# A change to a kernel

A Trainium2 kernel in Tile. Each change is traced through the code before it is run; then its result is given, and at the end why.

## The inputs

From the reference program:

~~~python
D_MODEL = 1024
BATCH = 1
SEQ = 512
DEPTH = 1
N_META = 16
CHUNK = 128
PAD_FRONT = CHUNK - N_META
D_MIX = D_MODEL
RET_HEADS = 4
RET_DK = D_MIX // 2 // RET_HEADS
RET_DV = D_MIX // 2 // RET_HEADS
MLSTM_HEADS = 4
MLSTM_DH = D_MIX // 2 // MLSTM_HEADS
CONV_K = 5
N_EXPERTS = 16
EC_CAPACITY = 2
D_FF = 128 * ((8 * D_MODEL // 3 + 127) // 128)
ROPE_BASE = 10000.0
EPS = 1e-6
NEG = -1e30
RET_QK = RET_HEADS * RET_DK
RET_V = RET_HEADS * RET_DV
ML_W = MLSTM_HEADS * MLSTM_DH
N_GATES = 4 * MLSTM_HEADS
PROJ_SIZES = (RET_QK, RET_QK, RET_V, RET_V, ML_W, ML_W, ML_W, ML_W, N_GATES)
PROJ_COLS = sum(PROJ_SIZES)
SPLIT_AT = tuple(int(s) for s in np.cumsum(PROJ_SIZES)[:-1])
N_MEM = 256
SSD_D_INNER = D_MODEL
SSD_HEAD_DIM = 64
SSD_HEADS = SSD_D_INNER // SSD_HEAD_DIM
SSD_GROUPS = 4
SSD_HEADS_PER_GROUP = SSD_HEADS // SSD_GROUPS
SSD_STATE = 128
SSD_CONV = 4
SSD_CHUNK = 128
SSD_CONV_DIM = SSD_D_INNER + 2 * SSD_GROUPS * SSD_STATE
DIL_HEADS_PER_GROUP = 4
def setup_inputs(seed=0):
    out = dict(first_inputs(seed))
    for name, value in second_inputs(seed + 1).items():
        if name != "x":
            out[name + "_2"] = value
    return out
def setup_inputs(seed=0):
    import zlib
    import numpy as np
    out = dict(_drawn_inputs(seed))
    spreads = {}
    factors = {'conv_b': 3.337,
     'dil_q_norm_w_2': 6.268,
     'dil_k_norm_w_2': 6.015,
     'mem_norm_w_2': 5.351,
     'mem_q_norm_w_2': 7.268,
     'mem_k_norm_w_2': 5.875,
     'ssd_conv_b_2': 8.0,
     'ssd_d_2': 8.0,
     'ssd_norm_w_2': 5.457,
     'norm_ffn_w_2': 3.942}
    for name, (base, spread) in spreads.items():
        noise = np.random.default_rng([zlib.crc32(name.encode()), seed]).standard_normal(out[name].shape)
        drawn = base * np.exp(spread * noise) if base else spread * noise
        out[name] = jnp.asarray(drawn.astype(out[name].dtype))
    for name, factor in factors.items():
        out[name] = (out[name] * factor).astype(out[name].dtype)
    return out
~~~

## The kernel

This version passes the check below. Parts that the changes do not touch are left out, as marked.

~~~python
import math
from contextlib import ExitStack
import numpy as np
import concourse.bass as bass
import concourse.tile as tile
from concourse import mybir
from concourse.masks import make_identity
F32 = mybir.dt.float32
F32R = mybir.dt.float32r
F16 = mybir.dt.float16
I32 = mybir.dt.int32
U32 = mybir.dt.uint32
AF = mybir.ActivationFunctionType
OP = mybir.AluOpType
AX = mybir.AxisListType
PSUM = bass.MemoryType.PSUM
EPS = 1e-6
P = 128
D = 1024
KD = D // P
NX = 512
NMETA = 16
NT = NX + NMETA
HALF = NT // 2
BIG = 1e30
KEY_TILES = [(0, NMETA)] + [(NMETA + P * i, P) for i in range(4)]
def f(ap):
    return ap.bitcast(F32) if ap.dtype == F32R else ap
class Ctx:
    def __init__(self, tc, es):
        self.tc, self.nc = tc, tc.nc
        nc = self.nc
        cp = es.enter_context(tc.tile_pool(name="consts", bufs=1))
        self.cp = cp
        self.ident = cp.tile([P, P], F32, name="ident")
        make_identity(nc, self.ident)
        self.ones = cp.tile([P, P], F32, name="ones")
        nc.gpsimd.memset(self.ones, 1.0)
        self.eps = cp.tile([P, 1], F32, name="eps")
        nc.gpsimd.memset(self.eps, EPS)
    def mm3(self, out, lhs, rhs, start, stop):
        (ah, al), (bh, bl) = lhs, rhs
        mm = self.nc.tensor.matmul
        mm(out, ah, bh, start=start, stop=False)
        mm(out, ah, bl, start=False, stop=False)
        mm(out, al, bh, start=False, stop=stop)
    def split(self, hi, lo, src, eng=None):
        self.nc.scalar.activation(hi, src, AF.Copy)
        (eng or self.nc.vector).tensor_tensor(lo, src, f(hi), OP.subtract)
    def rsqrt(self, pool, out, ss, n, shape, tag, tag2=None, steps=3):
        nc = self.nc
        a, b = (tag, tag2) if tag2 else (tag + "_v", tag + "_t")
        v = pool.tile(shape, F32, name="rsv", tag=a)
        t = pool.tile(shape, F32, name="rst", tag=b)
        nc.vector.tensor_scalar(v, ss, 1.0 / n, EPS, OP.mult, OP.add)
        nc.vector.tensor_scalar(t.bitcast(I32), v.bitcast(I32), 1, None, OP.logical_shift_right)
        nc.vector.tensor_scalar(out.bitcast(I32), t.bitcast(I32), -1, 0x5f3759df, OP.mult, OP.add)
        for _ in range(steps):
            nc.vector.tensor_tensor(t, out, out, OP.mult)
            nc.vector.scalar_tensor_tensor(t, t, -0.5, v, OP.mult, OP.mult)
            nc.vector.scalar_tensor_tensor(out, t, 1.5, out, OP.add, OP.mult)
def phase1(cx, A, h1_d, h1_keep, after_attention):
    tc, nc = cx.tc, cx.nc
    ident, ones = cx.ident, cx.ones
    es = ExitStack()
    st = Stream(cx, es, "p1", raw=2)
    yp = es.enter_context(tc.tile_pool(name="p1y", bufs=1))
    q_ = {n: yp.tile([P, 4, NT], F32, name=n) for n in ("rq", "mq")}
    eq = ExitStack()
    lp = eq.enter_context(tc.tile_pool(name="p1", bufs=1))
    q_.update({n: lp.tile([P, 4, NT], F32, name=n) for n in ("rk", "mk", "rg", "mo")})
    v_ = {n: lp.tile([P, 5, 512], F32, name=n) for n in ("mv", "rv")}
    rows = {n: lp.tile([P, NT], F32, name="g" + n) for n in ("li", "lf", "E0", "E1", "M0", "M1")}
    gcol = lp.tile([P, KD], F32, name="gcol")
    nc.scalar.dma_start(gcol, A["mix_g"])
    gates_b = lp.tile([8, 2], F32, name="gates_b")
    nc.scalar.dma_start(gates_b, A["b_gates"])
    convw = lp.tile([P, 8, 6], F32, name="convw")
    nc.scalar.dma_start(convw, A["conv"])
    nc.vector.tensor_scalar(convw, convw, 0.5, None, OP.mult)
    lg = lp.tile([P, 8], F32, name="lg")
    nc.scalar.dma_start(lg, A["ret_decay"].to_broadcast([P, 8]))
    gng = lp.tile([P, 8], F32, name="gng")
    nc.scalar.dma_start(gng, A["gn_g"])
    rstd = lp.tile([P, NT], F32, name="rstd")
    rstd_c = lp.tile([P, 5], F32, name="rstd_c")
    cos = lp.tile([P, NT], F32, name="cos")
    sin = lp.tile([P, NT], F32, name="sin")
    uh = lp.tile([P, KD, NT], F32R, name="uh")
    ul = lp.tile([P, KD, NT], F32R, name="ul")
    tp = eq.enter_context(tc.tile_pool(name="p1t", bufs=2))
    psum = eq.enter_context(tc.tile_pool(name="p1ps", bufs=3, space=PSUM))
    def half():
        return psum.tile([P, 512], F32, name="pj", tag="pj")[:, 0:HALF]
    hs = [slice(b * HALF, (b + 1) * HALF) for b in range(2)]
    onecol = lp.tile([P, 8, 8], F32, name="onecol")
# ... lines 97 to 99 left out
    onesd = lp.tile([P, P], F32, name="onesd")
# ... lines 101 to 105 left out
    with ExitStack() as e0:
        sp = e0.enter_context(tc.tile_pool(name="p1s", bufs=2))
        log_sigmoid(cx, sp, lg, lg, [P, 8], ("l0", "l1", "l2"))
        ss = [half(), half()]
        wg = sp.tile([P, KD, P], F32, name="wg", bufs=1)
        for k2 in range(4):
            h = sp.tile([P, 2, NT], F32, name="hT")
# ... lines 113 to 115 left out
            for j in range(2):
# ... lines 117 to 119 left out
                sq = sp.tile([P, NT], F32, name="sq")
# ... lines 121 to 123 left out
        wgh = sp.tile([P, KD, P], F32R, name="wgh", bufs=1)
        wgl = sp.tile([P, KD, P], F32R, name="wgl", bufs=1)
        cx.split(wgh, wgl, wg)
        var = sp.tile([P, NT], F32, name="var", tag="sq")
        for b in range(2):
            nc.vector.tensor_copy(var[:, hs[b]], ss[b])
        cx.rsqrt(sp, rstd, var, D, [P, NT], "sq", "rt")
        pc = half()
        for i, (m0, n) in enumerate(KEY_TILES):
# ... lines 133 to 147 left out
        nc.vector.tensor_scalar(lf, lf, gates_b[:, 1:2], None, OP.add)
        log_sigmoid(cx, sp, lf, lf, [8, NT], ("sq", "rt", "hT"))
    def project(name):
        if name in v_:
            for g in range(2):
                w = st.group(A["w_" + name][g])
                for i, (m0, n) in enumerate(KEY_TILES):
                    ps = psum.tile([P, 512], F32, name="pj", tag="pj")[:, 0:256]
# ... lines 156 to 159 left out
        for c in range(4):
            wh, wl = st.piece(A["w_" + name][c])
            dst = q_[name][:, c]
            a = tp.tile([P, NT + 4], F32, name="a")
            t = tp.tile([P, NT], F32, name="t")
# ... lines 165 to 196 left out
    ap = eq.enter_context(tc.tile_pool(name="p1a", bufs=1))
    wp = eq.enter_context(tc.tile_pool(name="p1w", bufs=5))
    psS = eq.enter_context(tc.tile_pool(name="p1S", bufs=2, space=PSUM))
    psA = eq.enter_context(tc.tile_pool(name="p1A", bufs=3, space=PSUM))
    scale = P ** -0.5
    wmeta = [ap.tile([P, HALF], F32, name=f"wm{i}") for i in range(2)]
    for t in wmeta:
        nc.gpsimd.memset(t, 0.0)
    def bank():
        return psA.tile([P, 512], F32, name="pa", tag="pa")[:, 0:HALF]
    def scores(k, q, i, b):
        m0, n = KEY_TILES[i]
        S = psS.tile([P, 512], F32, name="S", tag="S")[:, 0:HALF]
        nc.tensor.matmul(S[0:n], k[:, m0:m0 + n], q[:, hs[b]], start=True, stop=True)
        return S
    def norms(qn, kn, t0):
        var = rows["li"]
        pv_ = [bank(), bank()]
        for h in range(4):
            for b in range(2):
                pm = psS.tile([P, 512], F32, name="S", tag="S")[:, 0:HALF]
# ... lines 218 to 234 left out
    for d in range(2):
        rev = (lambda t: t[:, ::-1]) if d else (lambda t: t)
        F_, M_ = rows[f"E{d}"][0:8], rows[f"M{d}"][0:8]
        b_ = tp.tile([8, NT], F32, name="b_", tag="a")
# ... lines 239 to 243 left out
        bc = ap.tile([P, 5, 8], F32, name=f"bc{d}")
# ... lines 245 to 251 left out
    for d in range(2):
        m = ap.tile([P, NT], F32, name=f"dm{d}")
# ... lines 254 to 259 left out
    def span(d, i, b):
        m0, n = KEY_TILES[i]
        lo, hi = (0, m0 + n) if d else (m0, NT)
        lo, hi = max(lo, b * HALF), min(hi, (b + 1) * HALF)
        return lo - b * HALF, hi - b * HALF
    for h in range(4):
        for b in range(2):
            o = b * HALF
            mb, md = [], []
            for d in range(2):
                pb = bank()
                nc.tensor.matmul(pb, ident[:, 4 * d + h:4 * d + h + 1].to_broadcast([P, P]), rows[f"M{d}"][:, hs[b]], start=True, stop=True)
                m = wp.tile([P, HALF], F32, name=f"mb{d}", bufs=2)
                nc.scalar.activation(m, pb, AF.Copy)
                g = wp.tile([P, HALF], F32, name=f"md{d}", bufs=1)
# ... lines 275 to 278 left out
            psm = [wp.tile([P, HALF], F32, name=f"psm{d}", bufs=2) for d in range(2)]
# ... lines 280 to 283 left out
            def gather_(d, i, lo, hi, w):
                nc.tensor.matmul(acc[d][:, lo:hi], v_["mv"][:, i, h * P:(h + 1) * P], w[:, lo:hi],
                                 start=i == first[d], stop=i == last[d])
                nc.gpsimd.tensor_tensor(psm[d][:, lo:hi], psm[d][:, lo:hi], w[:, lo:hi], OP.add)
            first = {0: 0, 1: 4}
            last = {0: todo[0][-1], 1: [i for i in (4, 0, 1, 2, 3) if i in todo[1]][-1]}
            for i in (4, 0, 1, 2, 3):
# ... lines 291 to 293 left out
                S = scores(q_["mk"][:, h], q_["mq"][:, h], i, b)
                for d in (1, 0):
# ... lines 296 to 298 left out
                    w = wmeta[d] if i == 0 else wp.tile([P, HALF], F32, name="w")
# ... lines 300 to 314 left out
            for d in range(2):
# ... lines 316 to 318 left out
                pe = psS.tile([P, 512], F32, name="S", tag="S")[:, 0:HALF]
# ... lines 320 to 331 left out
    W = NT + 400
    delta = ap.tile([P, W], F32, name="delta")
    nc.gpsimd.iota(delta, pattern=[[1, W]], base=-400, channel_multiplier=-1, allow_small_or_imprecise_dtypes=True)
    nlg = ap.tile([P, 8], F32, name="nlg")
    nc.vector.tensor_scalar(nlg, lg, -1.0, None, OP.mult)
    for h in range(4):
        dec = wp.tile([P, W], F32, name="dec", bufs=2)
# ... lines 339 to 342 left out
        for b in range(2):
            acc = bank()
            for i, (m0, n) in enumerate(KEY_TILES):
                S = scores(q_["rk"][:, h], q_["rq"][:, h], i, b)
                w = wmeta[b] if i == 0 else wp.tile([P, HALF], F32, name="w")
# ... lines 348 to 361 left out
    op = es.enter_context(tc.tile_pool(name="p1o", bufs=1))
    po = es.enter_context(tc.tile_pool(name="p1po", bufs=7, space=PSUM))
    yh = op.tile([P, 8, NT], F32R, name="yh")
    yl = op.tile([P, 8, NT], F32R, name="yl")
    order = (4, 5, 6, 7, 0, 1, 2, 3)
    for k in order:
        cx.split(yh[:, k], yl[:, k], q_["mq" if k > 3 else "rq"][:, k % 4])
    keep = []
    for i, (m0, n) in enumerate(KEY_TILES):
# ... lines 371 to 373 left out
    for c in range(2):
        acc = [po.tile([P, 512], F32, name="po", tag="po") for _ in KEY_TILES]
        for kp in (2, 3, 0, 1):
            h, l = st.piece(A["w_out"][c, kp])
            for i, (m0, n) in enumerate(KEY_TILES):
                for j in range(2):
# ... lines 380 to 386 left out
    es.close()
def silu_of_double(nc, out, a, t):
    nc.scalar.activation(t, a, AF.Tanh)
    nc.vector.scalar_tensor_tensor(out, t, 1.0, a, OP.add, OP.mult)
def log_sigmoid(cx, pool, out, x, shape, tags):
    nc = cx.nc
    e, u, w = (pool.tile(shape, F32, name="lsg" + t, tag=t) for t in tags)
    nc.scalar.activation(e, x, AF.Abs)
    nc.scalar.activation(e, e, AF.Exp, scale=-1.0)
    nc.vector.tensor_scalar(u, e, 1.0, None, OP.add)
    nc.vector.scalar_tensor_tensor(e, u, -1.0, e, OP.add, OP.subtract)
    nc.vector.reciprocal(w, u)
    nc.vector.tensor_tensor(e, e, w, OP.mult)
    nc.scalar.activation(u, u, AF.Ln)
    nc.vector.tensor_tensor(u, u, e, OP.subtract)
    nc.vector.scalar_tensor_tensor(out, x, 0.0, u, OP.min, OP.subtract)
def chunks(w):
    return np.ascontiguousarray(w.reshape(-1, P, w.shape[1] // P, P).transpose(2, 1, 0, 3))
def columns(w, n):
    return np.ascontiguousarray(w.reshape(-1, 4, P, w.shape[1] // n, n).transpose(3, 0, 2, 1, 4))
def layout1(i):
    c = np.ascontiguousarray
    col = lambda a, n: c(a.reshape(n, P).T)
    o = {}
    h = np.concatenate([i["meta_tokens"], i["x"][0]], axis=0)
    o["hT"] = c(h.T.reshape(KD, P, NT).transpose(1, 0, 2))
    o["x"] = c(i["x"][0])
    o["meta"] = c(i["meta_tokens"])
    o["mix_g"] = col(i["mix_norm_g"][0], KD)
    w = i["w_in"][0]
    names = ("rq", "rk", "rv", "rg", "mq", "mk", "mv", "mo")
    part = {n: w[:, 512 * j:512 * j + 512] for j, n in enumerate(names)}
    for n in names:
        o["w_" + n] = columns(part[n], 256) if n in ("rv", "mv") else chunks(part[n])
    g = np.zeros((D, P), w.dtype)
    g[:, 0:8] = w[:, 4096:4104]
    g[:, 32:40] = w[:, 4104:4112]
    o["w_gates"] = c(g.reshape(KD, P, P).transpose(1, 0, 2))
    o["b_gates"] = c(i["b_gates"][0].reshape(2, 8).T)
    o["conv"] = c(np.concatenate([i["conv_w"][0], i["conv_b"]], axis=0).reshape(6, 8, P).transpose(2, 1, 0))
    o["ret_decay"] = c(i["ret_decay_logit"][0].reshape(1, 8))
    o["gn_g"] = col(np.concatenate([i["ret_gn_g"][0], i["mlstm_gn_g"][0]]), 8)
    o["w_out"] = c(i["w_out"][0].reshape(4, 2, P, 2, 512).transpose(3, 0, 2, 1, 4))
    inv = np.float32(10000.0) ** (-np.arange(64, dtype=np.float32) / np.float32(64))
    ang = np.arange(NT, dtype=np.float32)[None, :] * inv[:, None]
    o["cos"] = c(np.concatenate([np.cos(ang)] * 2).astype(np.float32))
    o["sin"] = c(np.concatenate([-np.sin(ang), np.sin(ang)]).astype(np.float32))
    return o
NE, CAP, DFF = 16, 66, 2816
NJ = DFF // 256
ROUNDS = (CAP + 7) // 8
def router(cx, A, u_d, keep, tok, gat):
    tc, nc = cx.tc, cx.nc
    ident = cx.ident
    with ExitStack() as es:
        rp = es.enter_context(tc.tile_pool(name="rt", bufs=1))
        tp = es.enter_context(tc.tile_pool(name="rt2", bufs=2))
        pt_ = es.enter_context(tc.tile_pool(name="rtp", bufs=2, space=PSUM))
        ps_ = es.enter_context(tc.tile_pool(name="rts", bufs=2, space=PSUM))
        g = rp.tile([P, D], F32, name="g")
        nc.gpsimd.dma_start(g, A["ffn_g"].to_broadcast([P, D]))
        wr = rp.tile([P, KD, NE], F32, name="wr")
        nc.gpsimd.dma_start(wr, A["w_router"])
        affT = rp.tile([NE, NT], F32, name="affT")
        for i, (m0, n) in enumerate(KEY_TILES):
            h = keep[i]
            sq = tp.tile([P, D], F32, name="sq")
            ss = tp.tile([P, 1], F32, name="ss")
            r = tp.tile([P, 1], F32, name="r")
            nc.scalar.activation(sq[0:n], h, AF.Square, accum_out=ss[0:n])
            cx.rsqrt(tp, r[0:n], ss[0:n], D, [n, 1], "rr")
            nc.vector.scalar_tensor_tensor(h, h, r[0:n], g[0:n], OP.mult, OP.mult)
            nc.gpsimd.dma_start(u_d[m0:m0 + n], h)
            uT = tp.tile([P, KD, P], F32, name="uT")
            for b in range(2):
                pt = pt_.tile([P, 4, P], F32, name="pt")
                for k in range(4):
                    c = (4 * b + k) * P
                    nc.tensor.transpose(pt[:, k, 0:n], h[:, c:c + P], ident[0:n, 0:n])
                nc.vector.tensor_copy(uT[:, 4 * b:4 * b + 4, 0:n], pt[:, :, 0:n])
            ps = ps_.tile([P, NE], F32, name="ps")
            for k in range(KD):
                nc.tensor.matmul(ps[0:n], uT[:, k, 0:n], wr[:, k], start=k == 0, stop=k == KD - 1)
            mx = tp.tile([P, 1], F32, name="mx")
            sm = tp.tile([P, 1], F32, name="sm")
            af = tp.tile([P, NE], F32, name="af")
            nc.vector.tensor_reduce(mx[0:n], ps[0:n], AX.X, OP.max, negate=True)
            nc.scalar.activation(af[0:n], ps[0:n], AF.Exp, bias=mx[0:n], accum_out=sm[0:n])
            nc.vector.reciprocal(sm[0:n], sm[0:n])
            nc.vector.tensor_scalar(af[0:n], af[0:n], sm[0:n], None, OP.mult)
            pa = ps_.tile([NE, P], F32, name="pa")
            nc.tensor.transpose(pa[:, 0:n], af[0:n], ident[0:n, 0:n])
            nc.vector.tensor_copy(affT[:, m0:m0 + n], pa[:, 0:n])
        val = rp.tile([NE, 8 * ROUNDS], F32, name="val")
        idx = rp.tile([NE, 8 * ROUNDS], U32, name="idx")
        for r in range(ROUNDS):
            v = val[:, 8 * r:8 * r + 8]
            nc.vector.max(v, affT)
            nc.vector.max_index(idx[:, 8 * r:8 * r + 8], v, affT)
            if r + 1 < ROUNDS:
                nc.vector.match_replace(affT, v, affT, -1.0)
        idf = rp.tile([NE, 8 * ROUNDS], F32, name="idf")
        nc.vector.tensor_copy(idf, idx)
        for src, dst in ((idf, tok), (val, gat)):
            pa = pt_.tile([P, NE], F32, name="pt")
            nc.tensor.transpose(pa[0:CAP], src[:, 0:CAP], ident[0:NE, 0:NE])
            nc.vector.tensor_copy(dst, pa[0:CAP])
def experts(cx, A, u_d, h_d, tok, gat, load):
    tc, nc = cx.tc, cx.nc
    ident = cx.ident
    es = ExitStack()
    wp = es.enter_context(tc.tile_pool(name="mw", bufs=8))
    tp = es.enter_context(tc.tile_pool(name="mt", bufs=2))
    pg = es.enter_context(tc.tile_pool(name="mpg", bufs=2, space=PSUM))
    px = es.enter_context(tc.tile_pool(name="mpx", bufs=1, space=PSUM))
    pd = es.enter_context(tc.tile_pool(name="mpd", bufs=2, space=PSUM))
    def tokens(e):
        xs = tp.tile([CAP, D], F32, name="xs")
        nc.gpsimd.indirect_dma_start(out=xs, out_offset=None, in_=u_d,
                                     in_offset=bass.IndirectOffsetOnAxis(ap=tok[:, e:e + 1], axis=0))
        xh = tp.tile([P, KD, CAP], F32R, name="xh")
        xl = tp.tile([P, KD, CAP], F32R, name="xl")
        for b in range(2):
            pt = px.tile([P, 4, P], F32, name="px", bufs=1)
            for k in range(4):
                c = (4 * b + k) * P
                nc.tensor.transpose(pt[:, k, 0:CAP], xs[:, c:c + P], ident[0:CAP, 0:CAP])
            cx.split(xh[:, 4 * b:4 * b + 4], xl[:, 4 * b:4 * b + 4], pt[:, :, 0:CAP])
        return xh, xl
    def pieces(w, n, tag, bufs):
        out = []
        for q in range(n):
            h = wp.tile([P, 1024], F32R, name=tag + "h", tag=tag + "h", bufs=bufs)
            l = wp.tile([P, 1024], F32R, name=tag + "l", tag=tag + "l", bufs=bufs)
            cx.split(h, l, w[:, 1024 * q:1024 * q + 1024])
            out.append((h, l))
        return out
    def down(st, hid, w, j):
        ph = px.tile([P, 2, P], F32, name="ph", bufs=1)
        for t in range(2):
            nc.tensor.transpose(ph[:, t, 0:CAP], hid[:, t * P:(t + 1) * P], ident[0:CAP, 0:CAP])
        hh = tp.tile([P, 2, CAP], F32R, name="hh")
        hl = tp.tile([P, 2, CAP], F32R, name="hl")
        cx.split(hh, hl, ph[:, :, 0:CAP])
        for t, (wh, wl) in enumerate(pieces(w, 2, "d", 3)):
            for c in range(2):
                s = slice(512 * c, 512 * c + 512)
                cx.mm3(st["acc"][:, c], (hh[:, t], hl[:, t]), (wh[:, s], wl[:, s]),
                       j == 0 and t == 0, j == NJ - 1 and t == 1)
    def finish(st):
        e = st["e"]
        ye = tp.tile([CAP, D], F32, name="ye")
        nc.vector.tensor_scalar(ye.rearrange("p (a b) -> p a b", a=2), st["acc"], gat[:, e:e + 1], None, OP.mult)
        nc.gpsimd.indirect_dma_start(out=h_d, out_offset=bass.IndirectOffsetOnAxis(ap=tok[:, e:e + 1], axis=0),
                                     in_=ye, in_offset=None, compute_op=OP.add)
    prev = None
    x = tokens(0)
    for e in range(NE):
        st = {"e": e, "acc": pd.tile([CAP, 2, 512], F32, name="acc")}
        xh, xl = x
        for j in range(NJ):
            wg, wd = load(e, j)
            gu = pg.tile([CAP, 512], F32, name="gu")
# ... lines 550 to 554 left out
            hid = tp.tile([CAP, 256], F32, name="hid")
            nc.scalar.activation(hid, gu[:, 0:256], AF.Silu)
            nc.vector.tensor_tensor(hid, hid, gu[:, 256:512], OP.mult)
            if prev:
                down(*prev)
                if prev[-1] == NJ - 1:
                    finish(prev[0])
            prev = (st, hid, wd, j)
            if j == NJ // 2 and e + 1 < NE:
                x = tokens(e + 1)
# ... lines 565 to 567 left out
def layout2(i):
    c = np.ascontiguousarray
    o = {}
    o["ffn_g"] = c(i["ffn_norm_g"][0].reshape(1, D))
    o["w_router"] = c(i["w_router"][0].reshape(KD, P, NE).transpose(1, 0, 2))
    g = i["w_gate"][0].reshape(NE, KD, P, NJ, 1, 256)
    u = i["w_up"][0].reshape(NE, KD, P, NJ, 1, 256)
    gu = np.concatenate([g, u], axis=4).transpose(0, 3, 2, 1, 4, 5).reshape(NE, NJ, P, 4096)
    d = i["w_down"][0].reshape(NE, NJ, 2, P, D).transpose(0, 1, 3, 2, 4).reshape(NE, NJ, P, 2048)
    o["moe_gu"], o["moe_d"] = c(gu), c(d)
    return o
SH, SG, NC = 16, 4, 4
class Stream:
    def __init__(self, cx, es, name, raw=3, split=4, side="left", width=1024, eng=None):
        self.cx, self.width, self.eng = cx, width, eng
        self.raw = es.enter_context(cx.tc.tile_pool(name=name + "r", bufs=raw, side=side))
        self.wp = es.enter_context(cx.tc.tile_pool(name=name + "w", bufs=split, side=side))
    def piece(self, src):
        nc = self.cx.nc
        n = src.shape[1] * src.shape[2]
        r = self.raw.tile([P, self.width], F32, name="wraw", tag="wraw")[:, 0:n]
        nc.sync.dma_start(r.rearrange("p (a b) -> p a b", a=src.shape[1]), src)
        h = self.wp.tile([P, self.width], F32R, name="wh", tag="wh")[:, 0:n]
        l = self.wp.tile([P, self.width], F32R, name="wl", tag="wl")[:, 0:n]
        self.cx.split(h, l, r, self.eng)
        v = "p (a b) -> p a b"
        return h.rearrange(v, a=src.shape[1]), l.rearrange(v, a=src.shape[1])
    def group(self, src):
        out = []
        for i in range(src.shape[0]):
            h, l = self.piece(src[i])
            out += [(h[:, j], l[:, j]) for j in range(src.shape[2])]
        return out
def memory_kv(cx, A, st, tp, sp, proj, bank, mkT, mv):
    nc = cx.nc
    memg = tp.tile([P, KD], F32, name="memg")
    nc.scalar.dma_start(memg, A["mem_g"])
    mkw = tp.tile([P, 768], F32, name="mkw")
    nc.scalar.dma_start(mkw, A["mem_kw"].to_broadcast([P, 768]))
    memh = tp.tile([P, KD, 256], F32R, name="memh")
    meml = tp.tile([P, KD, 256], F32R, name="meml")
    mr = tp.tile([P, 2], F32, name="mr")
    m = tp.tile([P, KD * 256], F32, name="m", tag="m").rearrange("p (a b) -> p a b", a=KD)
    nc.sync.dma_start(m, A["memT"])
    for k in range(KD):
        g = memg[:, k:k + 1]
        nc.scalar.activation(memh[:, k], m[:, k], AF.Copy, scale=g)
        nc.vector.scalar_tensor_tensor(meml[:, k], m[:, k], g, f(memh[:, k]), OP.mult, OP.subtract)
    m = tp.tile([P, KD * 256], F32, name="mt", tag="m").rearrange("p (a b) -> p a b", a=2)
    nc.sync.dma_start(m, A["mem"])
    for t in range(2):
        nc.scalar.activation(m[:, t], m[:, t], AF.Square, accum_out=mr[:, t:t + 1])
    cx.rsqrt(tp, mr, mr, D, [P, 2], "mr")
    mk = tp.tile([P, KD * 256], F32, name="mk", tag="m")[:, 0:1536].rearrange("p (a b) -> p a b", a=2)
    for g in range(6):
        w = st.group(A["w_mem"][g])
        for t in range(2):
            ps = proj()[:, 0:256]
            c = slice(t * P, (t + 1) * P)
            for k in range(KD):
                cx.mm3(ps, (memh[:, k, c], meml[:, k, c]), w[k], k == 0, k == KD - 1)
            o = 256 * (g % 3)
            nc.scalar.activation((mk if g < 3 else mv)[:, t, o:o + 256], ps, AF.Copy, scale=mr[:, t:t + 1])
    nc.gpsimd.memset(mkT[:, 1:7], 0.0)
    for t in range(2):
        head_rms(cx, sp, mk[:, t], 4, 192, mkw)
        for hp in range(2):
            pt = bank()
            for c in range(3):
                nc.tensor.transpose(pt[:, c * P:(c + 1) * P], mk[:, t, (3 * hp + c) * P:(3 * hp + c + 1) * P], cx.ident)
            m = slice(t * P, (t + 1) * P)
            for c, k, a, n in ((0, 0, 0, P), (1, 1, 0, 64), (1, 2, 64, 64), (2, 3, 0, P)):
                nc.vector.tensor_copy(mkT[a:a + n, 4 * hp + k, m], pt[a:a + n, c * P:(c + 1) * P])
def phase3(cx, A, h_d, x2_d, gate_d, h3_tile):
    tc, nc = cx.tc, cx.nc
    ident, ones = cx.ident, cx.ones
    es, eg = ExitStack(), ExitStack()
    mp = es.enter_context(tc.tile_pool(name="p3", bufs=1))
    st = Stream(cx, es, "p3", raw=2)
    pj = es.enter_context(tc.tile_pool(name="p3j", bufs=3, space=PSUM))
    pgp = es.enter_context(tc.tile_pool(name="p3g", bufs=5, space=PSUM))
    gs = Stream(cx, eg, "p3f", raw=2, split=3, side="right", width=512, eng=nc.gpsimd)
    gp = eg.enter_context(tc.tile_pool(name="p3ft", bufs=2, side="right"))
    def bank():
        return pgp.tile([P, 512], F32, name="pg", tag="pg")
    def proj():
        return pj.tile([P, 512], F32, name="pj", tag="pj")
    def rows(ps, lhs, w):
        for k in range(len(w)):
            cx.mm3(ps, lhs(k), w[k], k == 0, k == len(w) - 1)
    def chans(ps, w, rhs):
        n = w[0].shape[1]
        for k in range(n):
            cx.mm3(ps, (w[0][:, k], w[1][:, k]), rhs(k), k == 0, k == n - 1)
    def small(name, shape, src):
        t = mp.tile(shape, F32, name=name)
        nc.scalar.dma_start(t, src)
        return t
    g2 = small("g2", [P, KD], A["mix_g2"])
    conv2 = small("conv2", [P, 16, 5], A["conv2"])
    nc.vector.tensor_scalar(conv2, conv2, 0.5, None, OP.mult)
    dtb = small("dtb", [P, SH], A["dt_bias"].to_broadcast([P, SH]))
    aneg = small("aneg", [P, SH], A["a_log"].to_broadcast([P, SH]))
    dcol = small("dcol", [P, 8], A["ssd_d"])
    sng = small("sng", [P, 8], A["ssd_norm"])
    triI = mp.tile([P, P], F32, name="triI")
    triS = mp.tile([P, P], F32, name="triS")
    nc.gpsimd.affine_select(triI, ones, pattern=[[1, P]], compare_op=OP.is_ge, fill=0.0, base=0, channel_multiplier=-1)
    nc.gpsimd.affine_select(triS, ones, pattern=[[-1, P]], compare_op=OP.is_ge, fill=0.0, base=-1, channel_multiplier=1)
    rstd_c = mp.tile([P, NC], F32, name="rstd_c")
    rstd = mp.tile([P, NX], F32, name="rstd")
    uh = mp.tile([P, KD, NX], F32R, name="uh")
    ul = mp.tile([P, KD, NX], F32R, name="ul")
    u_all = lambda k: (uh[:, k], ul[:, k])
    mqT = mp.tile([P, 6, NX], F32, name="mqT")
    mkT = mp.tile([P, 8, 256], F32, name="mkT")
    mv = mp.tile([P, 2, 768], F32, name="mv")
    da = mp.tile([P, NC, SH], F32, name="da")
    dt = mp.tile([P, NC, SH], F32, name="dt")
    def gate_units():
        for b in range(3):
            for c in range(8):
                ps = proj()
                for k in range(KD):
                    if k % 4 == 0:
                        h, l = gs.piece(A["w_gate2"][b, c, :, k:k + 4])
                    cx.mm3(ps, (h[:, k % 4], l[:, k % 4]), u_all(k), k == 0, k == KD - 1)
                g = gp.tile([P, NX], F32, name="gu")
                nc.vector.tensor_tensor(g, ps, rstd, OP.mult)
                nc.scalar.activation(g, g, AF.Tanh, scale=0.5)
                nc.gpsimd.dma_start(gate_d[b, c], g)
                yield
    units = gate_units()
    def fill(n):
        for _ in range(n):
            next(units, None)
    with ExitStack() as e1:
        qp = e1.enter_context(tc.tile_pool(name="p3q", bufs=1))
        mq = qp.tile([P, NC, 768], F32, name="mq")
        e2 = ExitStack()
        sp = e2.enter_context(tc.tile_pool(name="p3r", bufs=1))
        mqw = sp.tile([P, 768], F32, name="mqw")
        nc.scalar.dma_start(mqw, A["mem_qw"].to_broadcast([P, 768]))
        kp = e2.enter_context(tc.tile_pool(name="p3kv", bufs=1))
        tp = e2.enter_context(tc.tile_pool(name="p3n", bufs=2))
        hs = mp.tile([P, 8, NX], F32, name="hs", tag="y_ssd").rearrange("p (i a) b -> p i (a b)", i=NC)
        hs = [hs[:, i] for i in range(NC)]
        r1 = tp.tile([P, NC], F32, name="r1", bufs=1)
        for i in range(NC):
            nc.sync.dma_start(hs[i], h_d[NMETA + i * P:NMETA + (i + 1) * P])
        gf = tp.tile([P, D], F32, name="gf", bufs=1)
        nc.scalar.dma_start(gf, A["final_g"].to_broadcast([P, D]))
        hT = [tp.tile([P, KD, P], F32, name="hT") for _ in range(2)]
# ... lines 721 to 744 left out
        for g in range(2):
            w = st.group(A["w_mq0"][g])
            for i in range(NC):
                ps = proj()[:, 0:256]
                rows(ps, u_tile(i), w)
                nc.scalar.activation(mq[:, i, 256 * g:256 * g + 256], ps, AF.Copy, scale=rstd_c[:, i:i + 1])
        w = st.group(A["w_mq1"])
        for i in range(NC):
            ps = proj()[:, 0:272]
            rows(ps, u_tile(i), w)
            nc.scalar.activation(mq[:, i, 512:768], ps[:, 0:256], AF.Copy, scale=rstd_c[:, i:i + 1])
            nc.vector.scalar_tensor_tensor(dt[:, i], ps[:, 256:272], rstd_c[:, i:i + 1], dtb, OP.mult, OP.add)
        memory_kv(cx, A, st, kp, sp, proj, bank, mkT, mv)
        for i in range(NC):
            head_rms(cx, sp, mq[:, i], 4, 192, mqw)
# ... lines 760 to 767 left out
        ls = sp.tile([P, NC, SH], F32, name="ls")
# ... lines 769 to 777 left out
    y_ssd = mp.tile([P, 8, NX], F32, name="y_ssd", tag="y_ssd")
    ssd(cx, A, st, proj, bank, chans, u_all, rstd, triI, triS, da, dt, conv2, dcol, sng, y_ssd, fill)
    em.close()
    cosr = mp.tile([P, NC, 8], F32, name="cosr")
    sinr = mp.tile([P, NC, 8], F32, name="sinr")
    posf = mp.tile([P, NC], F32, name="posf")
    kk = mp.tile([P, NC, 8], F32, name="kk")
    pos_i = mp.tile([P, NC], I32, name="pos_i")
# ... lines 786 to 802 left out
    y_dil = mp.tile([P, 2, NX], F32, name="y_dil", tag="mkT")
    dilated(cx, A, st, proj, bank, rows, chans, (uh, ul), rstd, rstd_c, triI, cosr, sinr, y_dil, fill)
    fill(24)
    eg.close()
    with ExitStack() as e1:
        tp = e1.enter_context(tc.tile_pool(name="p3o", bufs=1))
        t2 = e1.enter_context(tc.tile_pool(name="p3o2", bufs=2))
        mg = tp.tile([P, 8, NX], F32, name="mg")
        def halves(h, l, src, scale=1.0):
            for k in range(len(src)):
                nc.scalar.activation(h[:, k], src[k], AF.Copy, scale=scale)
                nc.vector.scalar_tensor_tensor(l[:, k], src[k], scale, f(h[:, k]), OP.mult, OP.subtract)
            return lambda k: (h[:, k], l[:, k])
        ya = halves(mp.tile([P, 8, NX], F32R, name="yah", tag="uh"), mp.tile([P, 8, NX], F32R, name="yal", tag="ul"),
                    [y_ssd[:, k] for k in range(8)])
        yb = halves(tp.tile([P, 8, NX], F32R, name="ybh"), mp.tile([P, 8, NX], F32R, name="ybl", tag="y_ssd"),
                    [y_dil[:, k] for k in range(2)] + [mqT[:, k] for k in range(6)])
        for b, (k0, k1) in enumerate(((0, 8), (8, 10), (10, 16))):
            y = ya if b == 0 else yb if b == 1 else lambda k: yb(k + 2)
            for k in range(KD):
                g = t2.tile([P, NX], F32, name="gl", bufs=4)
                nc.sync.dma_start(g, gate_d[b, k])
                if b != 1:
                    w = st.piece(A[f"w_br{b}"][k])
                elif k % 4 == 0:
                    w4 = st.piece(A["w_br1"][k // 4])
                if b == 1:
                    w = [t[:, :, (k % 4) * P:(k % 4 + 1) * P] for t in w4]
# ... lines 831 to 837 left out
        mb = halves(mp.tile([P, 8, NX], F32R, name="mgh", tag="uh"), mp.tile([P, 8, NX], F32R, name="mgl", tag="ul"),
# ... lines 839 to 842 left out
        for k in range(KD):
            ps = proj()
            chans(ps, st.piece(A["w_out2"][k]), mb)
            nc.vector.tensor_tensor(h3[:, k], h3[:, k], ps, OP.add)
    es.close()
    return h3
def head_rms(cx, pool, x, nh, n, w):
    nc = cx.nc
    sq = pool.tile([P, nh * n], F32, name="hrsq", tag="hrsq")
    r = pool.tile([P, nh], F32, name="hrr", tag="hrr")
    nc.scalar.activation(sq, x, AF.Square)
    nc.vector.tensor_reduce(r, sq.rearrange("p (a b) -> p a b", a=nh), AX.X, OP.add)
    cx.rsqrt(pool, r, r, n, [P, nh], "hr")
    x3 = x.rearrange("p (a b) -> p a b", a=nh)
    nc.vector.tensor_tensor(x3, x3, r.unsqueeze(2).to_broadcast([P, nh, n]), OP.mult)
    nc.gpsimd.tensor_tensor(x, x, w, OP.mult)
def ssd(cx, A, st, proj, bank, chans, u_all, rstd, triI, triS, da, dt, conv2, dcol, sng, ys, fill):
    tc, nc = cx.tc, cx.nc
    ident, ones = cx.ident, cx.ones
    with ExitStack() as e1:
        sp = e1.enter_context(tc.tile_pool(name="ssd", bufs=1))
        tp = e1.enter_context(tc.tile_pool(name="ssdt", bufs=2))
        dec = sp.tile([P, NC, SH], F32, name="dec")
        cd = sp.tile([P, NC, SH], F32, name="cd")
        acT = sp.tile([P, NX], F32, name="acT")
# ... lines 868 to 879 left out
        for g in range(SG):
            xbc = tp.tile([P, 4, NX], F32, name="xbc")
            for c in range(4):
                ps = proj()
                chans(ps, st.piece(A["w_ssd"][4 * g + c]), u_all)
                pad = tp.tile([P, NX + 3], F32, name="pad")
                acc = tp.tile([P, NX], F32, name="acc")
# ... lines 887 to 893 left out
            zT = tp.tile([P, 2, NX], F32, name="zT", bufs=1)
            for c in range(2):
                ps = proj()
                chans(ps, st.piece(A["w_z"][2 * g + c]), u_all)
                a = tp.tile([P, NX], F32, name="za", tag="acc")
                t = tp.tile([P, NX + 3], F32, name="zt", tag="pad")[:, 0:NX]
                nc.vector.scalar_tensor_tensor(a, ps, 0.5, rstd, OP.mult, OP.mult)
                silu_of_double(nc, zT[:, c], a, t)
            BT, CT = xbc[:, 2], xbc[:, 3]
            hs = slice(4 * g, 4 * g + 4)
            yd = [bank(), bank()]
            E = tp.tile([P, 2, NX], F32, name="E", bufs=1)
            sel = tp.tile([P, 2, 2, 64], F32, name="sel", bufs=1)
# ... lines 907 to 912 left out
            for c in range(NC):
# ... lines 914 to 917 left out
                xdt = tp.tile([P, 4, 64], F32, name="xdt")
# ... lines 919 to 922 left out
                cb = tp.tile([P, P], F32, name="cb")
                nc.vector.tensor_tensor(cb, pc[:, 0:P], triI, OP.mult)
                m4 = tp.tile([P, 4, P], F32, name="m4")
# ... lines 926 to 929 left out
                L = tp.tile([P, 4, P], F32, name="L")
# ... lines 931 to 940 left out
                if c < NC - 1:
                    Bt = tp.tile([P, P], F32, name="Bt")
                    nc.vector.tensor_copy(Bt, pt[:, 256:384])
                    xdd = tp.tile([P, 4, 64], F32, name="xdd")
# ... lines 945 to 947 left out
                    ns = tp.tile([P, 256], F32, name="ns")
# ... lines 949 to 956 left out
            for t in range(2):
                xd = tp.tile([P, NX], F32, name="xd", bufs=1)
# ... lines 959 to 963 left out
            r = tp.tile([P, NX], F32, name="rr", tag="acc")
# ... lines 965 to 969 left out
def dilated(cx, A, st, proj, bank, rows, chans, u, rstd, rstd_c, triI, cosr, sinr, ys, fill):
# ... lines 971 to 973 left out
    SC = 0.125
    with ExitStack() as e1:
        sp = e1.enter_context(tc.tile_pool(name="dil", bufs=1))
        tp = e1.enter_context(tc.tile_pool(name="dilt", bufs=2))
        band = sp.tile([P, 256], F32, name="band")
# ... lines 979 to 981 left out
        resm = sp.tile([P, P], F32, name="resm")
# ... lines 983 to 985 left out
        qkw = sp.tile([P, 512], F32, name="qkw")
        nc.scalar.dma_start(qkw, A["dil_w"].to_broadcast([P, 512]))
        num = [ys] + [sp.tile([P, 2, NX], F32, name=f"num{g}") for g in (1, 2)]
        kz = sp.tile([P, 4, NX], F32, name="kz")
        nc.gpsimd.memset(kz, 0.0)
        nmT = [sp.tile([P, NX], F32, name=f"nm{g}") for g in range(3)]
        smT = [sp.tile([4, NX], F32, name=f"sm{g}") for g in range(3)]
        for t in nmT:
            nc.gpsimd.memset(t, 0.0)
        def block(t, b):
            return t[:, b * P:(b + 1) * P]
        def natural(t, g):
            return t.rearrange("p (m q) -> p q m", q=(1, 4, 16)[g])
        def by(t, g):
            return t.rearrange("p (m q) -> p m q", q=(1, 4, 16)[g])
        def natural_in(t, g):
            return t.rearrange("p (q m) -> p m q", q=(1, 4, 16)[g])
        for g in range(3):
            q = (1, 4, 16)[g]
            qk = tp.tile([P, NC, 8, 64], F32, name="qk", bufs=1)
            for j in range(2):
                w = st.group(A["w_dqk"][g, j])
                for i in range(NC):
                    ps = proj()[:, 0:256]
# ... lines 1010 to 1014 left out
            dvT = tp.tile([P, 2, NX], F32, name="dvT", bufs=1)
            for c in range(2):
                ps = proj()
                chans(ps, st.piece(A["w_dv"][2 * g + c]), lambda k: (uh[:, k], ul[:, k]))
                nc.vector.tensor_tensor(natural_in(dvT[:, c], g), by(ps, g), by(rstd, g), OP.mult)
            ta = tp.tile([P, NC, 8, 8], F32, name="ta", bufs=1)
            tb = tp.tile([P, NC, 8, 8], F32, name="tb", bufs=1)
# ... lines 1022 to 1030 left out
            qT = tp.tile([P, 2, NX], F32, name="qT", bufs=1)
# ... lines 1032 to 1042 left out
            dv = tp.tile([P, 4, 256], F32, name="dv", bufs=1)
# ... lines 1044 to 1050 left out
            nmx = tp.tile([P, 4, 4], F32, name="nmx", bufs=1)
            nmxs = tp.tile([P, 4, 4], F32, name="nmxs", bufs=1)
            sm = tp.tile([P, 4, 4], F32, name="sm", bufs=1)
            pout = [bank(), bank()]
            for b in range(4):
# ... lines 1056 to 1059 left out
                for h0 in range(0, 4, nh):
                    hs = slice(h0, h0 + nh)
                    S = bank().rearrange("p (a b) -> p a b", a=nh)
                    Sm = tp.tile([P, 512], F32, name="Sm").rearrange("p (a b) -> p a b", a=nh)
# ... lines 1064 to 1074 left out
                    PT = tp.tile([P, nh, nk, P], F32, name="PT")
# ... lines 1076 to 1092 left out
        mn = tp.tile([4, NX], F32, name="mn", tag="Sm")
# ... lines 1094 to 1104 left out
        sel = sp.tile([P, 4, 64], F32, name="sel4")
# ... lines 1106 to 1115 left out
def memory(cx, es, bank, mqT, mkT, mv):
    tc, nc = cx.tc, cx.nc
    ident = cx.ident
    SC = 192 ** -0.5
    dims = (((0, 0), (1, 1)), ((1, 2), (2, 3)))
    parts = (((0, 0, 128, 0),), ((0, 0, 64, 128), (1, 64, 64, 0)), ((1, 0, 128, 64),))
    sp = es.enter_context(tc.tile_pool(name="mem", bufs=1))
    tp = es.enter_context(tc.tile_pool(name="memt", bufs=2))
    for hp in range(2):
        PT = sp.tile([P, 2, 2, NX], F32, name="PT")
        for i in range(NC):
            nm = tp.tile([P, 2], F32, name="nm")
            sm = tp.tile([P, 2], F32, name="sm")
            pr = tp.tile([P, 2, 256], F32, name="pr")
            S = bank().rearrange("p (a b) -> p a b", a=2)
# ... lines 1131 to 1150 left out
def layout3(i):
# ... lines 1152 to 1180 left out
    o["dil_w"] = c(np.concatenate([np.tile(i["dil_q_norm_w_2"][0], 4), np.tile(i["dil_k_norm_w_2"][0], 4)]).reshape(1, 512))
    o["mem_qw"] = c(np.tile(i["mem_q_norm_w_2"][0], 4).reshape(1, 768))
    o["mem_kw"] = c(np.tile(i["mem_k_norm_w_2"][0], 4).reshape(1, 768))
# ... lines 1184 to 1187 left out
PH, PK, TK = 8, 128, 16
GSCALE = 4096.0
def peer(cx, A, h3, act_d, gate_d, out):
    tc, nc = cx.tc, cx.nc
    ident, ones = cx.ident, cx.ones
    es = ExitStack()
    kp = es.enter_context(tc.tile_pool(name="pkeep", bufs=1))
    val = kp.tile([P, NC, 2 * PH, TK], F32, name="val")
    idx = kp.tile([P, NC, 2 * PH, TK], U32, name="idx")
    late = kp.tile([P, 4, NC, PK], F32, name="late")
    raw = es.enter_context(tc.tile_pool(name="pxr", bufs=3))
    wp = es.enter_context(tc.tile_pool(name="pxw", bufs=2))
    ap = es.enter_context(tc.tile_pool(name="pxa", bufs=2))
    hp = es.enter_context(tc.tile_pool(name="phn", bufs=1))
    hh = hp.tile([P, KD, NX], F32R, name="hh")
    hl = hp.tile([P, KD, NX], F32R, name="hl")
    r_col = hp.tile([P, NC], F32, name="r_col")
    with ExitStack() as e1:
        st = Stream(cx, e1, "pq", raw=2, side="right", eng=nc.gpsimd)
        tp = e1.enter_context(tc.tile_pool(name="pq", bufs=2, side="right"))
        up_ = e1.enter_context(tc.tile_pool(name="pqu", bufs=1))
        uh = up_.tile([P, KD, NX], F32R, name="uh")
        ul = up_.tile([P, KD, NX], F32R, name="ul")
        pj = e1.enter_context(tc.tile_pool(name="pqj", bufs=3, space=PSUM))
        pgp = e1.enter_context(tc.tile_pool(name="pqg", bufs=3, space=PSUM))
        fg = tp.tile([P, KD], F32, name="fg", bufs=1)
        nc.scalar.dma_start(fg, A["ffn_g2"])
        subk = tp.tile([P, 2 * PH, PK], F32, name="subk", bufs=1)
        nc.gpsimd.dma_start(subk, A["sub_keys"])
        pss = pgp.tile([P, NX], F32, name="pss", tag="pg")
        for k in range(KD):
            nc.scalar.activation(uh[:, k], h3[:, k], AF.Copy, scale=fg[:, k:k + 1])
            nc.vector.scalar_tensor_tensor(ul[:, k], h3[:, k], fg[:, k:k + 1], f(uh[:, k]), OP.mult, OP.subtract)
            sq = tp.tile([P, NX], F32, name="sq")
            nc.scalar.activation(sq, h3[:, k], AF.Square)
            nc.tensor.matmul(pss, ones, sq, start=k == 0, stop=k == KD - 1)
        r = tp.tile([P, NX], F32, name="r", bufs=1)
        cx.rsqrt(tp, r, pss, D, [P, NX], "pn")
        pg = pgp.tile([P, NX], F32, name="pg")
# ... lines 1227 to 1229 left out
        for g in range(4):
            for c in range(4):
                hc = 4 * g + c
                wh, wl = st.piece(A["w_query"][hc])
                ps = pj.tile([P, NX], F32, name="pj", tag="pj")
                for k in range(KD):
                    cx.mm3(ps, (wh[:, k], wl[:, k]), (uh[:, k], ul[:, k]), k == 0, k == KD - 1)
                q = tp.tile([P, NX], F32, name="q")
                nc.scalar.activation(q, ps, AF.Copy)
                pg = pgp.tile([P, NX], F32, name="pg")
                for i in range(NC):
                    nc.tensor.matmul(pg[:, i * P:(i + 1) * P], q[:, i * P:(i + 1) * P], subk[:, hc], start=True, stop=True)
                sc = late[:, c] if g == 3 else tp.tile([P, NC, PK], F32, name="sc")
# ... lines 1243 to 1246 left out
                if g == 0:
                    for k in (2 * c, 2 * c + 1):
                        hn = tp.tile([P, NX], F32, name="hn", tag="sq")
                        nc.vector.scalar_tensor_tensor(hn, h3[:, k], fg[:, k:k + 1], r, OP.mult, OP.mult)
                        cx.split(hh[:, k], hl[:, k], hn)
    eu = ExitStack()
    def y_pools():
        return eu.enter_context(tc.tile_pool(name="pyr", bufs=3, side="right"))
    def y_load(b):
        u = ypool.tile([P, D], F32, name="ur")
        nc.sync.dma_start(u, A["up"][b])
        g = ypool.tile([P, NX], F32, name="gr")
        nc.sync.dma_start(g, gate_d[b])
        a = ypool.tile([P, NX], F32, name="ar")
        nc.sync.dma_start(a, act_d[b])
        return u, a, g
    with ExitStack() as e1:
        pa = e1.enter_context(tc.tile_pool(name="pxp", bufs=3, space=PSUM))
        work = choose(cx, val, idx, late, r_col, gate_d)
        for b in range(PK):
            r = raw.tile([P, KD, PK], F32, name="dr")
            nc.sync.dma_start(r, A["down"][b])
            wh = wp.tile([P, KD, PK], F32R, name="dh")
            wl = wp.tile([P, KD, PK], F32R, name="dl")
            cx.split(wh, wl, r, nc.gpsimd if b < 12 else None)
            ps = pa.tile([P, NX], F32, name="pa")
            for k in range(KD):
                cx.mm3(ps, (wh[:, k], wl[:, k]), (hh[:, k], hl[:, k]), k == 0, k == KD - 1)
            a = ap.tile([P, NX], F32, name="a")
# ... lines 1276 to 1284 left out
    with eu:
        wp = eu.enter_context(tc.tile_pool(name="pyw", bufs=3))
        pa = eu.enter_context(tc.tile_pool(name="pyp", bufs=1, space=PSUM))
        acc = [pa.tile([P, NX], F32, name=f"acc{k}") for k in range(KD)]
        for b in range(PK):
# ... lines 1290 to 1292 left out
            wh = wp.tile([P, D], F32R, name="uh")
            wl = wp.tile([P, D], F32R, name="ul")
            cx.split(wh, wl, u)
            c = wp.tile([P, NX], F32, name="c")
            ch = wp.tile([P, NX], F32R, name="ch")
            cl = wp.tile([P, NX], F32R, name="cl")
            nc.vector.tensor_tensor(c, a, g, OP.mult)
            cx.split(ch, cl, c)
            for k in range(KD):
                s = slice(k * P, (k + 1) * P)
# ... lines 1303 to 1306 left out
def top16(nc, v, i, x):
    nc.vector.max(v[:, 0:8], x)
    nc.vector.max_index(i[:, 0:8], v[:, 0:8], x)
    nc.vector.match_replace(x, v[:, 0:8], x, -3e38)
    nc.vector.max(v[:, 8:16], x)
    nc.vector.max_index(i[:, 8:16], v[:, 8:16], x)
def choose(cx, val, idx, late, r_col, gate_d):
    tc, nc = cx.tc, cx.nc
    ident = cx.ident
    es = ExitStack()
    cp = es.enter_context(tc.tile_pool(name="ch1", bufs=1, side="right"))
    tp = es.enter_context(tc.tile_pool(name="ch2", bufs=2, side="right"))
    pt_ = es.enter_context(tc.tile_pool(name="chp", bufs=1, space=PSUM))
    pg_ = es.enter_context(tc.tile_pool(name="chg", bufs=2, space=PSUM))
    iota = cp.tile([P, P], F16, name="iota")
    nc.gpsimd.iota(iota, pattern=[[1, P]], base=0, channel_multiplier=0, allow_small_or_imprecise_dtypes=True)
    io16 = cp.tile([P, TK], F32, name="io16")
# ... lines 1324 to 1328 left out
    HB = 4
    TB = 8
    for i in range(NC):
        idf = tp.tile([P, 2 * PH, TK], F32, name="idf", bufs=1)
        nc.vector.tensor_copy(idf, idx[:, i])
        nc.vector.tensor_scalar(val[:, i], val[:, i], r_col[:, i:i + 1], None, OP.mult)
        top = tp.tile([P, PH, TK], F32, name="top")
        pos = tp.tile([P, PH, TK], U32, name="pos")
        v4 = val[:, i].rearrange("p (h c) k -> p h c k", c=2)
        for h0 in range(0, PH, HB):
            cand = tp.tile([P, HB, TK, TK], F32, name="cand")
# ... lines 1340 to 1346 left out
        g = tp.tile([P, PH, TK], F32, name="g")
        s = tp.tile([P, PH], F32, name="s")
# ... lines 1349 to 1354 left out
        slots = tp.tile([P, 4, PH * TK], F32, name="slots", bufs=1)
        ghi = tp.tile([P, PH * TK], F16, name="ghi", bufs=1)
# ... lines 1357 to 1361 left out
        for c in range(2):
            ri = tp.tile([P, PH, TK], U32, name="ri")
            rf = tp.tile([P, PH, TK], F32, name="rf")
# ... lines 1365 to 1370 left out
            for h0 in range(0, PH, HB):
                eq = tp.tile([P, HB, TK, TK], F32, name="eq")
# ... lines 1373 to 1378 left out
        pt = pt_.tile([P, 4, P], F32, name="pt")
        for c in range(4):
            nc.tensor.transpose(pt[:, c], slots[:, c], ident)
        sT = tp.tile([P, 4, P], F16, name="sT")
        nc.vector.tensor_copy(sT, pt)
        yield
        gs = cp.tile([P, PK, P], F32, name="gs")
        io = iota.unsqueeze(1).to_broadcast([P, TB, PK])
        before = None
        for t0 in range(0, P + TB, TB):
            built = None
            if t0 < P:
                e1, e2, bh, bl = (tp.tile([P, TB, PK], F16, name=n) for n in ("e1", "e2", "bh", "bl"))
# ... lines 1392 to 1398 left out
            if before:
                tb, e1, bh, bl = before
                for t1 in range(0, TB, 4):
                    pg = pg_.tile([P, 4, PK], F32, name="pg")
# ... lines 1403 to 1412 left out
def layout5(i):
    c = np.ascontiguousarray
    o = {}
    o["w_query"] = chunks(i["peer_w_query_2"][0])
    sk = i["peer_sub_keys_2"][0].reshape(2 * PH, PK, P)
    o["sub_keys"] = c(sk.transpose(2, 0, 1))
    o["ffn_g2"] = c(i["norm_ffn_w_2"][0].reshape(KD, P).T)
    o["down"] = c(i["peer_down_2"][0].reshape(PK, PK, KD, P).transpose(1, 3, 2, 0))
    o["up"] = c(i["peer_up_2"][0].reshape(PK, PK, D).transpose(1, 0, 2))
    return o
def program(tc, A, out):
    nc = tc.nc
    with ExitStack() as es:
        cx = Ctx(tc, es)
        dp = es.enter_context(tc.tile_pool(name="dram", bufs=1, space=bass.MemoryType.DRAM))
        h_d = dp.tile([NT, D], F32, name="h_d")
        u_d = dp.tile([NT, D], F32, name="u_d")
        act_d = dp.tile([PK, P, NX], F32, name="act_d")
        gate_d = dp.tile([PK, P, NX], F32, name="gate_d")
        x2_d = dp.tile([NC, P, KD, P], F32, name="x2_d")
        mix_d = dp.tile([3, KD, P, NX], F32, name="mix_d")
        mp = es.enter_context(tc.tile_pool(name="moe", bufs=1))
        tok = mp.tile([CAP, NE], U32, name="tok")
        gat = mp.tile([CAP, NE], F32, name="gat")
        er, ek = ExitStack(), ExitStack()
        keep, pools = [], {}
        def after_attention():
            pools["raw"] = er.enter_context(tc.tile_pool(name="moeraw", bufs=3, side="right"))
            pools["keep"] = ek.enter_context(tc.tile_pool(name="keep", bufs=1, side="right"))
        def h1_keep(i, n):
            keep.append(pools["keep"].tile([n, D], F32, name=f"h1_{i}"))
            return keep[-1]
        def load(e, j):
            g = pools["raw"].tile([P, 4096], F32, name="graw")
            nc.sync.dma_start(g, A["moe_gu"][e, j])
            d = pools["raw"].tile([P, 2048], F32, name="draw")
            nc.sync.dma_start(d, A["moe_d"][e, j])
            return g, d
# ... lines 1451 to 1455 left out
        def h3_tile():
            hp = es.enter_context(tc.tile_pool(name="h3", bufs=1, side="right"))
            return hp.tile([P, KD, NX], F32, name="h3")
        h3 = phase3(cx, A, h_d, x2_d, mix_d, h3_tile)
        peer(cx, A, h3, act_d, gate_d, out)
def kernel(**inputs):
# ... lines 1462 to 1468 left out
    A = {k[3:]: nc.dram_tensor(k, v.shape, mybir.dt.from_np(v.dtype), kind="ExternalInput").ap() for k, v in arrays.items()}
    out = nc.dram_tensor("out", (D, NX), F32, kind="ExternalOutput").ap()
# ... lines 1471 to 1475 left out
~~~

## The check

Each version is built for the chip and then run in the instruction-level simulator with its race detector on. The run must end, and the outputs must be finite and agree with the reference within bounds. A version can fail by a data race, a semaphore race, a deadlock, NaN or inf, wrong values, a read of memory that it has not written, or a refusal by the build. The simulator fills memory that was never written with NaN and refuses most reads of bytes that still belong to an earlier tile. Tile gives a tile its slot at its first write; tiles of one tag take their slots in the order in which the code first writes them, while other ready work may be reordered; a deadlock over slots is found when the kernel is built. The race detector takes semaphore waits and drains, with what follows from them, as order. Queue order serves between TensorE's matmuls and transposes, except in the row-tile case below; on another engine it does not order a compute instruction's write after an earlier compute instruction's read, whatever the distance. It also counts as data races, when nothing orders them, two engines on one PSUM bank and 32-partition quadrant, reads included; two matmuls from different row tiles of one tiling mode into one bank and quadrant; and two Pool instructions in which different Q7 cores both read or both write the same 16 partitions, the cores being counted from each operand's start partition. A wait on an engine's compute instruction covers its earlier compute instructions. Most reads of SBUF or PSUM bytes last written under another tensor's name are refused, padding included.

## Change 1, to the kernel above

~~~diff
--- before.py
+++ after.py
@@ -643,7 +643,7 @@
     ident, ones = cx.ident, cx.ones
     es, eg = ExitStack(), ExitStack()
     mp = es.enter_context(tc.tile_pool(name="p3", bufs=1))
-    st = Stream(cx, es, "p3", raw=2)
+    st = Stream(cx, es, "p3", raw=2, split=3)
     pj = es.enter_context(tc.tile_pool(name="p3j", bufs=3, space=PSUM))
     pgp = es.enter_context(tc.tile_pool(name="p3g", bufs=5, space=PSUM))
     gs = Stream(cx, eg, "p3f", raw=2, split=3, side="right", width=512, eng=nc.gpsimd)
~~~

### Trace

1. The diff has one hunk. In `phase3`, `st = Stream(cx, es, "p3", raw=2)` becomes `raw=2, split=3`. The default was `split=4`. The pool "p3w" therefore gets `bufs=3`, which means three slots for tag "wh" and three for tag "wl", each [P, 1024] F32R (4096 bytes per partition). Tag "wraw" keeps two slots. `gs` ("p3f"), phase 1's `st` ("p1") and the "pq" stream of `peer` are other objects and do not change. No PSUM pool, index or shape changes.

2. Space: two tags each lose one 4096-byte slot, so the pool shrinks by 8192 bytes per partition. Nothing grows, so this change cannot exhaust SBUF.

3. How many pieces must be live together? For `chans(ps, st.piece(...), ...)` it is one h/l pair, read by eight `mm3` calls and then dead. Three slots still allow two pieces of prefetch. In the branch loop, `w4 = st.piece(A["w_br1"][k // 4])` lives over four values of k, and for `b == 1` no other piece is taken in between. That is one live piece, so these users are closed.

4. `st.group` keeps all its pieces: `h, l = self.piece(src[i])` for each `src.shape[0]`, then `out += [(h[:, j], l[:, j]) ...]`. The number of pieces is set by the width. In `piece`, `n = src.shape[1] * src.shape[2]` must fit `[P, self.width]`, which is 1024. For the 256-column users (`w_mq0`, `w_mem`, `w_dqk`), four K chunks fit a piece, so eight chunks make two pieces if laid out as `columns` does. `layout3` is partly left out, so that layout is not confirmed for these names. Two live pieces fit in three slots.

5. `w = st.group(A["w_mq1"])` is different. The output is `proj()[:, 0:272]`, with `ps[:, 0:256]` and `ps[:, 256:272]` both used, so each `w[k]` is 272 columns wide. One piece holds at most 1024 // 272 = 3 chunks. `rows` runs k over `len(w)` against `u_tile(i)`, whose source has KD = 8 chunks of K. All pieces of one array share a shape, so the chunks per piece must divide 8. Three does not divide 8, and four would need 1088 columns. Two per piece gives 544 columns and four pieces; one per piece would give eight. The group therefore needs at least four h/l pairs, although the lines that lay out `w_mq1` are left out.

6. The slots by hand, taking tag "wh" on its own: pieces 0, 1 and 2 go to the three slots once the earlier `w_mq0` pieces are released. Piece 3's first write is `activation(hi, src, AF.Copy)` in `split`. It needs one of those three slots, and the first that can come free is that of piece 0, whose release depends on every reader of piece 0. Those readers include the matmuls with k = 0 and 1 for i = 0, 1, 2 and 3. Tag "wl" behaves the same way through its `tensor_tensor` write and the `mm(out, ah, bl, ...)` reads.

7. Could the scheduler move those reads ahead of piece 3's write, since they use only piece 0? For i = 0, k = 0 to 5 can run, while k = 6 and 7 need piece 3. For i = 1 and i = 2, k = 0 to 5 could in principle run into two more banks. `proj` draws from tag "pj" with `bufs=3`, and i = 3 is the fourth tile. Its first write is the k = 0 matmul, which needs one of the banks held by i = 0, 1 and 2. The bank of i = 0 is released only after its evacuation by `activation(mq[:, i, 512:768], ...)` and by the `dt` instruction. Both follow the k = 7 matmul of i = 0, which reads piece 3, and the banks of i = 1 and i = 2 wait for their own k = 7 matmuls in the same way.

8. The cycle is as follows. Piece 3's write waits for piece 0's release. That release waits for the i = 3, k = 0 matmul, which waits for a "pj" bank, all three being held by i = 0, 1 and 2. Each of those banks waits for its own k = 7 matmul, which waits for piece 3's write. Reordering cannot break it, because each edge is a data or slot dependency and every slot that would serve is held in the same way: each "pj" bank until a matmul has read piece 3, each piece until i = 3 has read it. With four slots piece 3 had its own slot, and the cycle did not exist.

9. Could a silent overwrite occur instead, giving wrong values? Tile emits a wait for the release rather than reusing a slot with pending readers. The result is therefore a wait without end, not stale weights. PSUM pairing and DMA ordering are untouched.

10. Weighing: one fault was found, certain on every schedule, and it is met while slots are being assigned at the build. The forecast is a deadlock over the "wh"/"wl" slots at the `w_mq1` group.

Verdict before the run: it deadlocks (chance of passing: 3 in 100).

### Result

The version deadlocked.

~~~text
DeadlockException: Deadlock detected!
Tile wraw_19544 (needed by I-19545, InstDMACopy from kernel.py::589) is waiting for a slot of tag 'wraw' (without tag= or offset=, a tile's tag is its name) of pool 'p3fr' (bufs=2); all of that tag's slots are held by wraw_19503, wraw_19526.
Tile wh_19505 (needed by I-19507, InstActivation from kernel.py::48) is waiting for a slot of tag 'wh' (without tag= or offset=, a tile's tag is its name) of pool 'p3fw' (bufs=3); all of that tag's slots are held by wh_19446, wh_19464, wh_19487.
Tile wh_18491 (needed by I-18493, InstActivation from kernel.py::48) is waiting for a slot of tag 'wh' (without tag= or offset=, a tile's tag is its name) of pool 'p3w' (bufs=3); all of that tag's slots are held by wh_18473, wh_18479, wh_18485.
Tile wraw_18653 (needed by I-18654, InstDMACopy from kernel.py::589) is waiting for a slot of tag 'wraw' (without tag= or offset=, a tile's tag is its name) of pool 'p3r' (bufs=2); all of that tag's slots are held by wraw_18489, wraw_18647.
Tile pj_18576 (needed by I-18577, InstMatmult from kernel.py::44) is waiting for a slot of tag 'pj' (without tag= or offset=, a tile's tag is its name) of pool 'p3j' (bufs=3); all of that tag's slots are held by pj_18495, pj_18522, pj_18549.
If the tiles on a line above must be live at the same time, raise bufs= for their tag or give some of them another tag.
  line 1471, in kernel: with tile.TileContext(nc) as tc:
~~~

## Trying a fix

Steps 5 to 8 found this fault. The message's 'p3w' line has wh_18491 waiting on wh_18473, wh_18479 and wh_18485, and its 'p3j' line has pj_18576 waiting on pj_18495, pj_18522 and pj_18549: the fourth piece and the fourth output tile of the `w_mq1` group.

~~~diff
--- before.py
+++ after.py
@@ -749,8 +749,15 @@
                 rows(ps, u_tile(i), w)
                 nc.scalar.activation(mq[:, i, 256 * g:256 * g + 256], ps, AF.Copy, scale=rstd_c[:, i:i + 1])
-        w = st.group(A["w_mq1"])
+        wq1 = A["w_mq1"]
+        per = wq1.shape[2]
+        qacc = [bank()[:, 0:272] for _ in range(NC)]
+        for pc1 in range(wq1.shape[0]):
+            wqh, wql = st.piece(wq1[pc1])
+            for i in range(NC):
+                for j1 in range(per):
+                    k1 = per * pc1 + j1
+                    cx.mm3(qacc[i], u_tile(i)(k1), (wqh[:, j1], wql[:, j1]), k1 == 0, k1 == KD - 1)
         for i in range(NC):
-            ps = proj()[:, 0:272]
-            rows(ps, u_tile(i), w)
+            ps = qacc[i]
             nc.scalar.activation(mq[:, i, 512:768], ps[:, 0:256], AF.Copy, scale=rstd_c[:, i:i + 1])
             nc.vector.scalar_tensor_tensor(dt[:, i], ps[:, 256:272], rstd_c[:, i:i + 1], dtb, OP.mult, OP.add)
~~~

Each `w_mq1` piece now feeds all four row tiles and is then dead, so three slots suffice. The four sums stay open in four of the five "pg" banks, one bank each, and every sum keeps its order over K. No pool grows. The two-piece groups still fit. The remaining risks are a "pg" tile held open by left-out lines, or a left-out user of `st` that needs four pieces; both look unlikely. Chance of passing: 90 in 100.

The patched version passed the check.

The run confirms that a `w_mq1` piece can give up its slot before the fourth is needed; the patched version was not run on a chip. The patch cures the fault for the check and keeps `split=3`. In exchange it holds four "pg" banks, and no sum is complete before the last piece is read. That the other groups have two pieces rests on left-out layouts; the run shows only that they do not deadlock.

## Why change 1 failed

Pieces that must be live together need as many slots as there are pieces. The rule comes from `st.group`, which keeps every piece, and from Tile, which frees a slot only after its tile's last access, for these pieces a read. The default `split=4` gave each of the four `w_mq1` pieces a slot of its own before the change.

On a chip. The build stops while the instructions are being ordered, so no program exists and nothing reaches a chip.

The trace in hindsight. The forecast was right. Step 5 decided it, by deriving at least four pieces from the 272 columns against 1024, and steps 6 to 8 closed the cycle through "pj". With the layout of `w_mq1` left out, step 5 left the count open between four pieces and eight; the message bears out four. Step 4 rested on the left-out layout of the 256-column groups. The patched version keeps three slots and passes, which fits step 4 but does not prove the piece counts there.

To carry over. When a change lowers the slot count of a weight stream, find the helper that keeps several pieces live across a loop, and count its pieces from the widest chunk against the piece width. Where that count exceeds the slots, check whether the loop's outputs can all hold banks at once. If they can, taking the pieces in the outer loop lets each piece die early; if they cannot, the last reads of the first piece wait for a bank whose sum needs the piece that has no slot.
